# Opening phase: adaLN weight tiles moved to their own seven-slot staging ring, with the plan, semaphores, load order and warm-up transposes that go with it

A Trainium2 kernel in raw Bass, reviewed for correctness before it was run.

## The reference

~~~python
import math
import jax, jax.numpy as jnp
from jax import lax
import numpy as np
D_MODEL = 2048
BATCH = 1
SEQ = 256
DEPTH = 1
CHUNK = 64
Q_BLOCK = 128
MIX_WIDTH = D_MODEL
MLA_HEADS = 8
MLA_Q_RANK = 512
MLA_KV_RANK = 256
MLA_NOPE_DIM = 128
MLA_ROPE_DIM = 64
MLA_V_DIM = 128
FOX_HEADS = 8
FOX_HEAD_DIM = 128
D_FF = 5632
MACARON_WEIGHT = 0.5
ROPE_THETA = 10000.0
EPS = 1e-6
N_MOD = 9
FOX_WIDTH = FOX_HEADS * FOX_HEAD_DIM
IN_SIZES = (MLA_Q_RANK, MLA_KV_RANK, MLA_ROPE_DIM, FOX_WIDTH, FOX_WIDTH, FOX_WIDTH, FOX_HEADS)
IN_WIDTH = sum(IN_SIZES)
IN_OFFSETS = tuple(int(v) for v in np.cumsum(IN_SIZES)[:-1])
kernel_name = "hybrid_mla_fox_macaron_adaln_block"
def rmsnorm(x, g):
    xf = x.astype(jnp.float32)
    xf = xf * lax.rsqrt(jnp.mean(xf * xf, axis=-1, keepdims=True) + EPS)
    return xf.astype(x.dtype) * g
def modulate(h, shift, scale):
    return h * (1 + scale[:, None, :]) + shift[:, None, :]
def swiglu(h, w_gate, w_up, w_down):
    return (jax.nn.silu(h @ w_gate) * (h @ w_up)) @ w_down
def rotary(x, pos):
    half = x.shape[-1] // 2
    inv = ROPE_THETA ** (-jnp.arange(half, dtype=jnp.float32) / half)
    ang = pos.astype(jnp.float32)[:, None] * inv[None, :]
    cos = jnp.cos(ang)[None, :, None, :].astype(x.dtype)
    sin = jnp.sin(ang)[None, :, None, :].astype(x.dtype)
    x1, x2 = x[..., :half], x[..., half:]
    return jnp.concatenate([x1 * cos - x2 * sin, x1 * sin + x2 * cos], axis=-1)
def blocked_attention(q, k, v, scale, logit_fn):
    S = q.shape[1]
    outs = []
    for i in range(S // Q_BLOCK):
        q0 = i * Q_BLOCK
        kv_len = q0 + Q_BLOCK
        s = jnp.einsum('bqhd,bkhd->bhqk', q[:, q0:kv_len], k[:, :kv_len]).astype(jnp.float32) * scale
        p = jax.nn.softmax(logit_fn(s, q0, kv_len), axis=-1)
        outs.append(jnp.einsum('bhqk,bkhd->bqhd', p.astype(v.dtype), v[:, :kv_len]))
    return jnp.concatenate(outs, axis=1)
def chunk_causal_logits(s, q0, kv_len):
    t = q0 + jnp.arange(Q_BLOCK)
    src = jnp.arange(kv_len)
    mask = (src[None, :] // CHUNK) <= (t[:, None] // CHUNK)
    return jnp.where(mask[None, None], s, -jnp.inf)
def hybrid_mixer(h, pos, w_in, b_forget, g_q_a, w_uq, g_kv_a, w_ukv, w_o):
    B, S, _ = h.shape
    proj = h @ w_in
    q_a, kv_a, k_pe, fq, fk, fv, f_logit = jnp.split(proj, IN_OFFSETS, axis=-1)
    q = (rmsnorm(q_a, g_q_a) @ w_uq).reshape(B, S, MLA_HEADS, MLA_NOPE_DIM + MLA_ROPE_DIM)
    kv = (rmsnorm(kv_a, g_kv_a) @ w_ukv).reshape(B, S, MLA_HEADS, MLA_NOPE_DIM + MLA_V_DIM)
    k_nope, v_mla = kv[..., :MLA_NOPE_DIM], kv[..., MLA_NOPE_DIM:]
    q_mla = jnp.concatenate([q[..., :MLA_NOPE_DIM], rotary(q[..., MLA_NOPE_DIM:], pos)], axis=-1)
    k_rope = rotary(k_pe[:, :, None, :], pos)
    k_mla = jnp.concatenate(
        [k_nope, jnp.broadcast_to(k_rope, (B, S, MLA_HEADS, MLA_ROPE_DIM))], axis=-1)
    o_mla = blocked_attention(q_mla, k_mla, v_mla,
                              1.0 / math.sqrt(MLA_NOPE_DIM + MLA_ROPE_DIM), chunk_causal_logits)
    log_f = jax.nn.log_sigmoid((f_logit + b_forget).astype(jnp.float32))
    cum = jnp.cumsum(log_f, axis=1).transpose(0, 2, 1)
    def fox_logits(s, q0, kv_len):
        bias = cum[:, :, q0:kv_len, None] - cum[:, :, None, :kv_len]
        t = q0 + jnp.arange(Q_BLOCK)
        mask = jnp.arange(kv_len)[None, :] <= t[:, None]
        return jnp.where(mask[None, None], s + bias, -jnp.inf)
    o_fox = blocked_attention(fq.reshape(B, S, FOX_HEADS, FOX_HEAD_DIM),
                              fk.reshape(B, S, FOX_HEADS, FOX_HEAD_DIM),
                              fv.reshape(B, S, FOX_HEADS, FOX_HEAD_DIM),
                              1.0 / math.sqrt(FOX_HEAD_DIM), fox_logits)
    o = jnp.concatenate([o_mla.reshape(B, S, MLA_HEADS * MLA_V_DIM),
                         o_fox.reshape(B, S, FOX_WIDTH)], axis=-1)
    return o @ w_o
def setup_inputs(seed: int = 0) -> dict:
    key = jax.random.key(seed)
    ks = jax.random.split(key, 32)
    f32 = jnp.float32
    L, D = DEPTH, D_MODEL
    def w(k, shape, fan_in, mult=1.0):
        return jax.random.normal(k, shape, f32) * (mult * fan_in ** -0.5)
    def gain(k, dim):
        return 1.0 + 0.05 * jax.random.normal(k, (L, dim), f32)
    return {
        "x": jax.random.normal(ks[0], (BATCH, SEQ, D), f32),
        "c": jax.random.normal(ks[1], (BATCH, D), f32),
        "w_ada": w(ks[2], (L, D, N_MOD * D), D, 0.5),
        "b_ada": 0.02 * jax.random.normal(ks[3], (L, N_MOD * D), f32),
        "g_ffn1_pre": gain(ks[4], D),
        "g_ffn1_post": gain(ks[5], D),
        "w1_gate": w(ks[6], (L, D, D_FF), D),
        "w1_up": w(ks[7], (L, D, D_FF), D),
        "w1_down": w(ks[8], (L, D_FF, D), D_FF),
        "g_mix_pre": gain(ks[9], D),
        "g_mix_post": gain(ks[10], D),
        "w_in": w(ks[11], (L, D, IN_WIDTH), D),
        "b_forget": jax.random.uniform(ks[12], (L, FOX_HEADS), f32, 1.0, 4.0),
        "g_q_a": gain(ks[13], MLA_Q_RANK),
        "w_uq": w(ks[14], (L, MLA_Q_RANK, MLA_HEADS * (MLA_NOPE_DIM + MLA_ROPE_DIM)), MLA_Q_RANK),
        "g_kv_a": gain(ks[15], MLA_KV_RANK),
        "w_ukv": w(ks[16], (L, MLA_KV_RANK, MLA_HEADS * (MLA_NOPE_DIM + MLA_V_DIM)), MLA_KV_RANK),
        "w_o": w(ks[17], (L, MIX_WIDTH, D), MIX_WIDTH),
        "g_ffn2_pre": gain(ks[18], D),
        "g_ffn2_post": gain(ks[19], D),
        "w2_gate": w(ks[20], (L, D, D_FF), D),
        "w2_up": w(ks[21], (L, D, D_FF), D),
        "w2_down": w(ks[22], (L, D_FF, D), D_FF),
    }
def reference(x, c, w_ada, b_ada, g_ffn1_pre, g_ffn1_post, w1_gate, w1_up, w1_down,
              g_mix_pre, g_mix_post, w_in, b_forget, g_q_a, w_uq, g_kv_a, w_ukv, w_o,
              g_ffn2_pre, g_ffn2_post, w2_gate, w2_up, w2_down):
    pos = jnp.arange(x.shape[1])
    cond = jax.nn.silu(c)
    for l in range(DEPTH):
        mod = cond @ w_ada[l] + b_ada[l]
        sh1, sc1, gt1, sh2, sc2, gt2, sh3, sc3, gt3 = jnp.split(mod, N_MOD, axis=-1)
        h = modulate(rmsnorm(x, g_ffn1_pre[l]), sh1, sc1)
        y = rmsnorm(swiglu(h, w1_gate[l], w1_up[l], w1_down[l]), g_ffn1_post[l])
        x = x + MACARON_WEIGHT * gt1[:, None, :] * y
        h = modulate(rmsnorm(x, g_mix_pre[l]), sh2, sc2)
        y = hybrid_mixer(h, pos, w_in[l], b_forget[l], g_q_a[l], w_uq[l], g_kv_a[l], w_ukv[l], w_o[l])
        x = x + gt2[:, None, :] * rmsnorm(y, g_mix_post[l])
        h = modulate(rmsnorm(x, g_ffn2_pre[l]), sh3, sc3)
        y = rmsnorm(swiglu(h, w2_gate[l], w2_up[l], w2_down[l]), g_ffn2_post[l])
        x = x + MACARON_WEIGHT * gt3[:, None, :] * y
    return x
_drawn_inputs = setup_inputs
def setup_inputs(seed=0):
    import zlib
    import numpy as np
    out = dict(_drawn_inputs(seed))
    spreads = {}
    factors = {'g_ffn1_pre': 5.306,
     'g_ffn1_post': 6.992,
     'g_mix_pre': 3.447,
     'g_mix_post': 3.882,
     'g_q_a': 8.0,
     'g_kv_a': 6.447,
     'g_ffn2_pre': 5.647,
     'g_ffn2_post': 8.0}
    for name, (base, spread) in spreads.items():
        noise = np.random.default_rng([zlib.crc32(name.encode()), seed]).standard_normal(out[name].shape)
        drawn = base * np.exp(spread * noise) if base else spread * noise
        out[name] = __import__('jax').numpy.asarray(drawn.astype(out[name].dtype))
    for name, factor in factors.items():
        out[name] = (out[name] * factor).astype(out[name].dtype)
    return out
~~~

## The kernel before

This version passed the check below.

Parts that the change does not touch are left out, as marked.

~~~python
from contextlib import ExitStack
import numpy as np
import concourse.bass as bass
from concourse import mybir
F32 = mybir.dt.float32
F32R = mybir.dt.float32r
BF16 = mybir.dt.bfloat16
ALU = mybir.AluOpType
ACT = mybir.ActivationFunctionType
AX_X = mybir.AxisListType.X
P = 128
SEQ = 256
TT = SEQ // P
D = 2048
KD = D // P
FF = 5632
Q_RANK, KV_RANK = 512, 256
NOPE, ROPE, DV = 128, 64, 128
HEADS = 8
CHUNK = 64
EPS = 1e-6
N_MOD = 9
IN_WIDTH = Q_RANK + KV_RANK + ROPE + 3 * HEADS * P + HEADS
NB = 512
FB = FF // NB
DB = D // NB
QK = NOPE + ROPE
MLA_SCALE = float(QK) ** -0.5
FOX_SCALE = float(P) ** -0.5
MASKED = -1e38
C_ID, C_TRI, C_ONE = 0, P, 2 * P
C_COS, C_SIN = 3 * P, 3 * P + TT * ROPE // 2
C_ALL = 3 * P + TT * ROPE
G_PRE = {"ffn1": 144, "mix": 176, "ffn2": 208}
G_POST = {"ffn1": 160, "mix": 192, "ffn2": 224}
G_QA, G_KV = 240, 244
V_ROWS = 246
RING = 8
HI_RING = 4
OPEN = 8
OPEN_FF = OPEN // 2
def pattern(n_w, ada_after):
    seq = []
    for u in range(n_w):
        seq.append(("W", u))
        for _ in range(ada_after.count(u)):
            seq.append(("A", sum(k == "A" for k, _ in seq)))
    return seq
def woven(text):
    return [(kind, text[:n].count(kind)) for n, kind in enumerate(text)]
class Block:
    def __init__(self, at, seq, products, slot0=None):
        self.r, self.w, self.a, self.g, self.m = at["r"], at["w"], at["a"], at["g"], at["m"]
        self.seq = seq
# ... lines 55 to 71 left out
        return (self.a + u) // 8, (self.a + u) % 8
    def slot_of(self, u):
        return u // 8 if self.slot0 is None else (self.quarter(u)[0] - self.slot0) % 2
def make_plan():
    at = dict(r=0, w=0, a=0, g=0, m=0)
    pl = {}
    pl["pre"] = [Block(at, woven(text), 3 * OPEN * (e == 1)) for e, text in enumerate(
        (16 * "A", "AAAW" + 9 * "AW" + 2 * "AAW", 16 * "AW", 16 * "AW" + 4 * "W"))]
    gu_ada = pattern(16, [4, 5, 7, 8, 10, 11, 13, 14])
    gu = pattern(16, [])
    gu_ada0 = pattern(16, list(range(8, 16)))
    open_q = at["a"] // 8
    pl["gu1"] = [Block(at, woven(text), 2, open_q) for text in ("WWAWAW", "WWAWAW", "WWAWWA", "WWAWAW")]
    pl["gu1"] += [Block(at, gu_ada, 2) for b in range(OPEN_FF, FB)]
    pl["down1"] = [Block(at, pattern(22, list(range(4, 20))), 1) for n in range(DB)]
# ... lines 87 to 122 left out
def build(nc, A, const, out):
    pl, tp, taken, order = make_plan()
    ctx = ExitStack()
    with ctx:
        def sb(name, shape, dt=F32):
            return ctx.enter_context(nc.sbuf_tensor(name, shape, dt))
        def sem(name):
            return ctx.enter_context(nc.semaphore(name))
# ... lines 131 to 136 left out
        with nc.sbuf_tensor("raw", [P, RING, 2, NB], F32) as raw:
# ... lines 138 to 147 left out
        with ExitStack() as mix:
            def mx(name, shape, dt=F32):
                return mix.enter_context(nc.sbuf_tensor(name, shape, dt))
# ... lines 151 to 162 left out
            cumT = mx("cumT", [P, SEQ])
        chunk = SEQ
        with ExitStack() as start:
            start_acc = start.enter_context(nc.sbuf_tensor("start_acc", [P, 2, 2, NB], F32))
            start.enter_context(nc.sbuf_tensor("start_gap", [P, 8 * chunk], F32))
            part = [start.enter_context(nc.sbuf_tensor("part0", [P, OPEN_FF, TT, NB], F32))]
            start.enter_context(nc.sbuf_tensor("start_gap2", [P, (FF // P - 16) * chunk], F32))
            part.append(start.enter_context(nc.sbuf_tensor("part1", [P, OPEN_FF, TT, NB], F32)))
        hid_hi = sb("hid_hi", [P, FF // P, SEQ], F32R)
        hid_lo = sb("hid_lo", [P, FF // P, SEQ], F32R)
        cst = sb("cst", [P, C_ALL])
        msk = sb("msk", [P, 3, P], BF16)
        col = sb("col", [P, V_ROWS])
# ... lines 176 to 193 left out
        pair = [ctx.enter_context(nc.psum_tensor(f"pair{i}", [P, TT, NB], F32)) for i in range(2)]
        tps = ctx.enter_context(nc.psum_tensor("tps", [P, 2, NB], F32))
        mps = ctx.enter_context(nc.psum_tensor("mps", [P, 2, NB], F32))
# ... lines 197 to 221 left out
        xn_ready_a = sem("xn_ready_a")
        cols_full = sem("cols_full")
        setup = sem("setup")
        c_ready = sem("c_ready")
        gain_ready = sem("gain_ready")
        restored = sem("restored")
        rot_ready = sem("rot_ready")
        fz_v = sem("fz_v")
        fz_a = sem("fz_a")
        cum_full = sem("cum_full")
        cum_ready = sem("cum_ready")
        score_full = sem("score_full")
        nbias_ready = sem("nbias_ready")
        exp_ready = sem("exp_ready")
        prob_ready = sem("prob_ready")
        o_full = sem("o_full")
        ohi_ready = sem("ohi_ready")
        o_ready = sem("o_ready")
        SMALL = 16 * 7
        doubled = [pl["win"][1].r_of(u) for u in range(8)]
        def landed(r, i=0, per=0):
            extra = sum(q <= r and q % RING == r % RING for q in doubled)
            return 16 * (r // RING + 1 + extra) + (i * (16 * per // RING) if per else 0)
        def plus(n, i, per):
            return n + i * per if per else n
        N_X0, N_Y1, N_X1, N_QA, N_KV, N_YM, N_XM, N_Y2 = 0, 1, 3, 4, 5, 6, 8, 9
        SQ = {N_Y1: 0, N_QA: 8, N_KV: 10, N_YM: 12, N_Y2: 20}
        XSQ = {N_X0: 0, N_X1: 4, N_XM: 8}
        XN = {"ffn1": 0, "mix": DB, "ffn2": 2 * DB}
        HR = {"ffn1": 0, "mix": 8, "qa": 16, "kv": 18, "ffn2": 19}
        TH = {}
# ... lines 253 to 256 left out
        XB = D // 2
        DG = {"ffn1": 0, "mix": 4, "ffn2": 8}
        N_ATT = 2 * HEADS
        RUNS = {"gu1": ((OPEN_FF, FB - OPEN_FF),), "gu2": ((1, 1), (2, 2), (4, 1), (5, FB - 5))}
# ... lines 261 to 268 left out
        def _(sp):
            ada = A["w_ada"].rearrange("(p j) n -> p j n", j=KD)
            def load(r, src, n=NB, i=0, per=0, per_w=0, more=None):
                if r >= RING:
                    before = r - RING
                    assert not per or order[before:r] == order[before + per:r + per]
                    if order[before] == "W":
                        sp.wait_ge(w_used, plus(order[:before + 1].count("W"), i, per_w))
                    else:
                        sp.wait_ge(raw_used, plus(before + 1, i, per))
                sp.dma_start(raw[:, r % RING, :, 0:n], src).then_inc(raw_landed[r % RING], 16)
                if more is not None:
                    sp.dma_start(raw[:, r % RING, :, n:n + more.shape[2]], more).then_inc(raw_landed[r % RING], 16)
            def stream(b, unit, i=0, per=0, per_w=0, per_q=0):
                for n, (kind, u) in enumerate(b.seq):
                    if kind == "W":
# ... lines 285 to 296 left out
            both = A["w_ada"].rearrange("(p j) (v n) -> p j v n", j=KD, n=D)
            def start_unit(w):
                turn, at, half = w // (2 * OPEN), w // 2 % OPEN, w % 2
                v = A["w1_up" if at % 2 else "w1_gate"].rearrange("(k p) n -> p k n", p=P)
                k, c0 = 4 * turn + 2 * half, at // 2 * NB
                return v[:, k:k + 2, c0:c0 + NB], NB, None
            for e, b in enumerate(pl["pre"]):
                for n, (kind, u) in enumerate(b.seq):
                    if kind == "A":
                        load(b.r + n, both[:, u, 0:2, e * NB:(e + 1) * NB])
                    else:
                        load(b.r + n, start_unit(b.w + u)[0])
                    if e == 0 and n == 1:
                        for t in range(TT):
                            sp.dma_start(x[:, t, :], A["x"][t * P:(t + 1) * P, :]).then_inc(x_landed, 16)
            for b in pl["gu1"][:OPEN_FF]:
                stream(b, lambda u: start_unit(b.w + u))
            for f, gu, down in (("1", "gu1", "down1"), ("2", "gu2", "down2")):
                wg, wu, wd = A[f"w{f}_gate"], A[f"w{f}_up"], A[f"w{f}_down"]
                if f == "2":
                    stream(pl[gu][0], gate_up(wg, wu, 0))
# ... lines 318 to 332 left out
                for b in range(8):
                    if b == 1:
                        v = unit_of(w_in, kvn, kv0)
                        stream(pl["win"][1], lambda u: (v(u)[0], kvn, lg[:, 2 * u:2 * u + 2, IN_WIDTH - HEADS:IN_WIDTH]))
                        sp.wait_ge(w_used, pl["down1"][-1].w_end)
                        sp.dma_start(sel[:], const["sel"].rearrange("k (h p) -> k h p", h=HEADS)).then_inc(sel_landed, 16)
                    else:
                        at = 0 if b == 0 else Q_RANK + kvn + (b - 2) * NB
# ... lines 341 to 351 left out
            for n in range(4):
                t, c = n // 2, slice(n % 2 * XB, (n % 2 + 1) * XB)
                sp.wait_ge(x_ready, 4 * 2 + n + 1)
                sp.dma_start(out[t * P:(t + 1) * P, c], x[:, t, c]).then_inc(out_stored, 16)
            sp.wait_ge(out_stored, 16 * 4)
        @block.scalar
        def _(act):
            def hi_unit(b, u, i=0, per=0, per_w=0, n=NB):
                r, w = b.r_of(u), b.w + u
                act.wait_ge(raw_landed[r % RING], landed(r, i, per))
                if per or w >= HI_RING:
                    act.wait_ge(w_used, plus(w - HI_RING + 1, i, per_w))
                nc.scalar.activation(w_hi[:, w % HI_RING, :, 0:n], raw[:, r % RING, :, 0:n], ACT.Copy).then_inc(hi_ready, 1)
            def square_x(k, n):
                t, c = n // 2, slice(n % 2 * XB, (n % 2 + 1) * XB)
                if k == N_X0:
                    act.wait_ge(x_landed, 16 * TT)
                else:
                    act.wait_ge(x_ready, 4 * {N_X1: 0, N_XM: 1}[k] + n + 1)
# ... lines 371 to 375 left out
            def normalise(k, tiles=(1,)):
                act.wait_ge(ref_ready, k + 1)
                for h in range(DB):
                    c = slice(h * NB, (h + 1) * NB)
                    for t in tiles:
                        nc.scalar.activation(y[:, t, c], x[:, t, c], ACT.Copy,
                                             scale=rstd[:, t:t + 1]).then_inc(xn_ready_a if t else xn_ready, 1)
            def root(k, t=slice(0, TT)):
                act.wait_ge(ms_ready, k + 1)
                nc.scalar.activation(rstd[:, t], inv_ms[:, t], ACT.Sqrt).then_inc(rstd_ready, 1)
# ... lines 386 to 397 left out
            def modulate_piece(cp, name, h0, v):
                t0 = tp[name]
                if taken[t0 + cp][0] == "a":
# ... lines 401 to 403 left out
                    if name == "mod1":
                        act.wait_ge(gain_ready, cp // 2 + 1)
                    for c in range(2):
                        k, half = 2 * cp + c, slice(c * SEQ, (c + 1) * SEQ)
# ... lines 408 to 414 left out
            def silu(b, i=0, per_w=0, per_g=0, t_prev=None, per_t=0, w=8):
# ... lines 416 to 420 left out
                ins.then_inc(evac[b.g % 2], 1)
            def hi_hid(t0, c0, i=0, per_t=0):
                for k in range(2):
                    act.wait_ge(t_full, plus(t0 + k + 1, i, per_t))
# ... lines 425 to 438 left out
            def branch_end(b, k_y, half, k_x=None, following=None):
                warm_root()
                for t in range(TT):
# ... lines 442 to 446 left out
                    nc.scalar.activation(s[:, t, :], pair[b.g % 2][:, t, :], ACT.Square,
                                         accum_out=ssq[:, t, DB - 1:DB]).then_inc(sq_ready, 1)
                    root(k_y + t, slice(t, t + 1))
                    if k_x is not None and t == 0:
# ... lines 451 to 453 left out
                if k_x is not None:
# ... lines 455 to 459 left out
                    root(k_x)
            act.dma_start(c_col[:, 0, :], A["c"].rearrange("o (p j) -> (o p) j", j=KD)).then_inc(c_landed, 16)
            act.dma_start(cst[:], const["cst"]).then_inc(small_landed, 16)
            act.dma_start(y[:, 0, 2 * P:4 * P], const["masks"]).then_inc(small_landed, 16)
            act.dma_start(y[:, 0, 0:P], A["b_ada"].rearrange("(r c) -> r c", c=P)[0:P, :]).then_inc(small_landed, 16)
            act.dma_start(y[0:N_MOD * KD - P, 0, P:2 * P],
                          A["b_ada"].rearrange("(r c) -> r c", c=P)[P:, :]).then_inc(small_landed, 16)
            act.dma_start(y[N_MOD * KD - P:G_QA - P, 0, P:2 * P], const["gains"]).then_inc(small_landed, 16)
            act.dma_start(y[G_QA - P:V_ROWS - P, 0, P:2 * P], const["gains_a"]).then_inc(small_landed, 16)
            act.dma_start(fz[:, 0, 0, :], A["b_forget"].rearrange("(o h) -> o h", o=1).to_broadcast([P, HEADS])).then_inc(small_landed, 16)
            act.wait_ge(c_landed, 16)
            nc.scalar.activation(c_col[:, 1, :], c_col[:, 0, :], ACT.Silu).then_inc(c_ready, 1)
            for n in range(4):
                square_x(N_X0, n)
            root(N_X0)
            act.wait_ge(cols_full, 1)
# ... lines 476 to 478 left out
                hi_unit(b, u)
            def put_back(v):
                act.drain()
                for t in range(TT):
                    ins = nc.scalar.activation(pair[v % 2][:, t, :], partial(v)[:, t, :], ACT.Copy)
                ins.then_inc(restored, 1)
            modulate_piece(0, "mod1", HR["ffn1"], 0)
            start_hi(0)
            modulate_piece(1, "mod1", HR["ffn1"], 0)
            for w in range(1, 4):
                start_hi(w)
            for v in range(4 * OPEN):
                turn, at = v // OPEN, v % OPEN
                if v < 4 * OPEN - 2:
                    start_hi(2 * v + 4)
                    start_hi(2 * v + 5)
                if turn < 3 and at == OPEN - 3:
# ... lines 496 to 511 left out
            for f, gu, down in (("1", "gu1", "down1"), ("2", "gu2", "down2")):
# ... lines 513 to 560 left out
                for n in range(1, 8):
                    for u in range(8):
# ... lines 563 to 566 left out
                        if (n, u) == (4, 2):
                            act.wait_ge(fz_v, 1)
                            nc.scalar.activation(fz[:, 3], fz[:, 2], ACT.Exp, scale=-1.0).then_inc(fz_a, 1)
                        if (n, u) == (5, 1):
                            act.wait_ge(fz_v, 2)
                            nc.scalar.activation(fz[:, 4], fz[:, 3], ACT.Ln).then_inc(fz_a, 1)
                        if u == 4:
                            if n == 1:
# ... lines 575 to 652 left out
        def _(dve):
            def lo_unit(b, u, i=0, per=0, per_w=0, n=NB):
                r, w = b.r_of(u), b.w + u
                dve.wait_ge(hi_ready, plus(w + 1, i, per_w))
                nc.vector.tensor_tensor(w_lo[:, r % RING, :, 0:n], raw[:, r % RING, :, 0:n],
                                        w_hi[:, w % HI_RING, :, 0:n], ALU.subtract).then_inc(raw_used, 1)
            def ada_unit(b, n, a, i=0, per=0):
                r, q, (_, j0) = b.r + n, b.slot_of(a), b.quarter(a)
                if j0:
                    dve.drain()
                dve.wait_ge(raw_landed[r % RING], landed(r, i, per))
                for k in range(2):
                    j = 2 * j0 + k
# ... lines 666 to 668 left out
                    if j == 0:
                        ins = nc.vector.tensor_scalar(total, raw[:, r % RING, k, :], c_col[:, 1, j:j + 1],
                                                      None, ALU.mult)
                    else:
                        ins = nc.vector.scalar_tensor_tensor(total, raw[:, r % RING, k, :], c_col[:, 1, j:j + 1],
                                                             total, ALU.mult, ALU.add)
                ins.then_inc(raw_used, 1)
            def start_ada(b, n, j, e):
                r, total = b.r + n, start_acc[:, e % 2]
                dve.wait_ge(raw_landed[r % RING], landed(r))
                if j == 0:
                    ins = nc.vector.tensor_scalar(total, raw[:, r % RING], c_col[:, 1, 0:1], None, ALU.mult)
                else:
                    dve.drain()
                    ins = nc.vector.scalar_tensor_tensor(total, raw[:, r % RING], c_col[:, 1, j:j + 1],
                                                         total, ALU.mult, ALU.add)
                ins.then_inc(raw_used, 1)
            def run(b, tasks=None, i=0, per=0, per_w=0, start=0, stop=None, n=NB, before=None):
                a = b.seq.index(("W", start)) if start else 0
                z = b.seq.index(("W", stop)) if stop else len(b.seq)
                for at in range(a, z):
                    kind, u = b.seq[at]
                    if kind == "A":
                        ada_unit(b, at, u, i, per)
# ... lines 693 to 695 left out
                    if tasks and u in tasks:
                        tasks[u]()
                    lo_unit(b, u, i, per, per_w, n)
            def mod_columns(b, i=0, per_q=0):
                k, c0 = DB * len(b.sums), plus(DB * b.sums[0], i, DB * per_q)
                dve.wait_ge(sum_ready, plus(b.m + 1, i, int(per_q > 0)))
                if b in pl["pre"]:
                    c0 = DB * pl["pre"].index(b)
                    of = lambda v: v[:, 0:2 * KD].rearrange("p (v k) -> p v k", v=2)[:, :, c0:c0 + DB]
                    nc.vector.tensor_tensor(of(mod), mps[:, 0, 0:k].rearrange("p (v k) -> p v k", v=2), of(col),
                                            ALU.add).then_inc(mod_ready, 1)
                    return
                for j in range(len(b.sums)):
                    nc.vector.tensor_reduce(ada_sum[:, j * DB:(j + 1) * DB],
                                            mps[:, j, :].rearrange("p (c k) -> p c k", c=DB), AX_X, ALU.add)
                dve.drain()
                nc.vector.tensor_tensor(mod[:, bass.ds(c0, k)], ada_sum[:, 0:k], col[:, bass.ds(c0, k)],
                                        ALU.add).then_inc(mod_ready, 1)
            def power(k, width, columns, t=slice(0, TT)):
                if k in XSQ:
                    dve.wait_ge(xsq_ready, XSQ[k] + TT * columns)
# ... lines 717 to 726 left out
                nc.vector.reciprocal(inv_ms[:, t], ms[:, t]).then_inc(ms_ready, 1)
            def refine(k, t=slice(0, TT)):
                dve.wait_ge(rstd_ready, k + 1)
                r, v, m = rstd[:, t], newton[:, t], ms[:, t]
# ... lines 731 to 733 left out
                dve.drain()
                nc.vector.scalar_tensor_tensor(r, v, 1.5, r, ALU.add, ALU.mult).then_inc(ref_ready, 1)
                dve.drain()
            def normalise_tile0(k):
                refine(k)
                for h in range(DB):
                    c = slice(h * NB, (h + 1) * NB)
                    nc.vector.tensor_scalar(y[:, 0, c], x[:, 0, c], rstd[:, 0:1], None, ALU.mult).then_inc(xn_ready, 1)
            def lo_piece(th, cp, dst_hi, dst_lo):
                dve.wait_ge(t_hi, TH[th] + cp + 1)
                nc.vector.tensor_tensor(dst_lo[:, 2 * cp:2 * cp + 2, :],
# ... lines 745 to 758 left out
            def modulate(name, shift, b):
# ... lines 760 to 781 left out
                run(b, start=6)
            def gain_columns(v, pre):
                nc.vector.scalar_tensor_tensor(a_col[:], mod[:, (v + 1) * KD:(v + 2) * KD], 1.0,
                                               col[:, pre:pre + KD], ALU.add, ALU.mult)
                dve.drain()
                return mod[:, v * KD:(v + 1) * KD]
            def gate_columns(v, post, weight):
                nc.vector.scalar_tensor_tensor(g_col[:], mod[:, v * KD:(v + 1) * KD], weight,
                                               col[:, post:post + KD], ALU.mult, ALU.mult)
                dve.drain()
            def diagonals(j, place, free=None):
                if free is not None:
                    dve.wait_ge(t_full, free + 1)
# ... lines 795 to 798 left out
            def hidden(b, i=0, per_w=0, per_g=0):
# ... lines 800 to 804 left out
                ins.then_inc(evac[g % 2], 1)
            def lo_hid(t0, th0, c0, i=0, per_t=0):
                for k in range(2):
                    dve.wait_ge(t_hi, plus(th0 + k + 1, i, per_t))
# ... lines 809 to 820 left out
            def branch_end(b, k, gate, gate_fill, following=None):
                for t in range(TT):
# ... lines 823 to 826 left out
                    for h in range(2):
                        c = slice(h * XB, (h + 1) * XB)
                        nc.vector.scalar_tensor_tensor(x[:, t, c], y[:, t, c], rstd[:, of_t], x[:, t, c],
                                                       ALU.mult, ALU.add).then_inc(x_ready, 1)
                    if following is not None:
                        lo_unit(following, t)
            pre = pl["pre"]
            dve.wait_ge(c_ready, 1)
            def small_tiles():
                dve.wait_ge(small_landed, SMALL)
                nc.vector.tensor_copy(msk[:, 0, :], ident)
                nc.vector.tensor_copy(msk[:, 1:3, :], y[:, 0, 2 * P:4 * P].rearrange("p (m q) -> p m q", m=2))
                dve.wait_ge(cols_full, 1)
                nc.vector.tensor_copy(col[:], mps[:, 1, 0:V_ROWS]).then_inc(setup, 1)
                dve.wait_ge(setup, 1)
            for n in range(16):
                if n == 2:
                    small_tiles()
                if n == 6:
                    power(N_X0, D, 2)
                if n == 7:
                    refine(N_X0)
                start_ada(pre[0], n, n, 0)
            def quarter_columns(e):
                mod_columns(pre[e])
                dve.drain()
                k = slice(DB * e, DB * (e + 1))
                nc.vector.scalar_tensor_tensor(a_col[:, k], mod[:, KD:2 * KD][:, k], 1.0,
                                               col[:, G_PRE["ffn1"]:G_PRE["ffn1"] + KD][:, k],
                                               ALU.add, ALU.mult).then_inc(gain_ready, 1)
                dve.drain()
            for e in range(1, 4):
                for n, (kind, u) in enumerate(pre[e].seq):
                    turn, place = divmod(pre[e].w + u, 2 * OPEN)
                    if e == 1 and (kind, u) == ("A", 2):
                        quarter_columns(0)
                    if kind == "A":
                        start_ada(pre[e], n, u, e)
                        continue
                    if place < 2 and turn == 0:
                        lo_piece("mod1", place, h_hi, h_lo)
                    if place == 0 and turn:
                        lo_piece("mod1", 2 * turn, h_hi, h_lo)
                        lo_piece("mod1", 2 * turn + 1, h_hi, h_lo)
                    if place == 2 * OPEN - 2:
                        quarter_columns(turn + 1)
                    lo_unit(pre[e], u)
            lo_piece("mod1", 6, h_hi, h_lo)
            lo_piece("mod1", 7, h_hi, h_lo)
            for n, b in enumerate(pl["gu1"][:OPEN_FF]):
                run(b, {3: lambda: hidden(pl["gu1"][n - 1])} if n else None)
                if n:
                    lo_hid(tp["hid1"] + 2 * (n - 1), TH["hid1"] + 2 * (n - 1), 4 * (n - 1))
            for f, gu, down in (("1", "gu1", "down1"), ("2", "gu2", "down2")):
# ... lines 881 to 928 left out
                def take_qa():
                    b = win[0]
                    refine(N_QA)
                    for t in range(TT):
                        ins = nc.vector.tensor_scalar(y[:, t, 0:Q_RANK], pair[b.g % 2][:, t, :], rstd[:, t:t + 1],
                                                      None, ALU.mult)
                    ins.then_inc(evac[b.g % 2], 1)
                def take_kv():
                    b = win[1]
                    bank = pair[b.g % 2]
                    nc.vector.tensor_copy(kpe[:, 0], bank[:, :, KV_RANK:KV_RANK + ROPE])
                    nc.vector.tensor_tensor(fz[:, 1], bank[:, :, KV_RANK + ROPE:KV_RANK + ROPE + HEADS],
                                            fz[:, 0, 0:1, :].to_broadcast([P, TT, HEADS]), ALU.add)
                    refine(N_KV)
                    for t in range(TT):
                        ins = nc.vector.tensor_scalar(y[:, t, Q_RANK:Q_RANK + KV_RANK], bank[:, t, 0:KV_RANK],
                                                      rstd[:, t:t + 1], None, ALU.mult)
# ... lines 946 to 968 left out
                def before_unit(n, u):
# ... lines 970 to 1005 left out
                    if (n, u) == (4, 5):
                        dve.wait_ge(fz_a, 1)
                        nc.vector.tensor_scalar(fz[:, 3], fz[:, 3], 1.0, None, ALU.add).then_inc(fz_v, 1)
                    if (n, u) == (5, 4):
                        dve.wait_ge(fz_a, 2)
                        nc.vector.scalar_tensor_tensor(fz[:, 4], fz[:, 1], 0.0, fz[:, 4], ALU.min,
                                                       ALU.subtract).then_inc(fz_v, 1)
                    if (n, u) == (6, 3):
                        dve.wait_ge(cum_full, 1)
                        nc.vector.tensor_copy(cumT[0:HEADS, :], mps[0:HEADS, 1, 0:SEQ]).then_inc(cum_ready, 1)
                for n in range(1, 8):
                    run(win[n], n=KV_RANK + ROPE + HEADS if n == 1 else NB, before=lambda u: before_unit(n, u))
# ... lines 1018 to 1036 left out
                for n in range(N_ATT + 6):
                    if n < N_ATT:
# ... lines 1039 to 1046 left out
                        nc.vector.tensor_scalar(nbias[:, n % 2, :], nmax[:, n % 2, :],
                                                -(FOX_SCALE if n < HEADS else MLA_SCALE), None,
                                                ALU.mult).then_inc(nbias_ready, 1)
                    m = n - 2
                    if 0 <= m < N_ATT:
# ... lines 1052 to 1086 left out
        def _(pe):
            def tile_products(b, u, t, lhs_hi, lhs_lo, k0, g, first, last, n=NB, added=False):
# ... lines 1089 to 1097 left out
                return ins
            def unit(b, u, lhs_hi, lhs_lo, k0, g, first, last, i=0, per=0, per_w=0, n=NB, added=False):
                pe.wait_ge(raw_used, plus(b.r_of(u) + 1, i, per))
                for t in range(TT):
                    ins = tile_products(b, u, t, lhs_hi, lhs_lo, k0, g, first, last, n, added)
                ins.then_inc(w_used, 1)
            def skewed_units(b, lhs_hi, lhs_lo, chunk_of, i=0, per=0):
                for t in range(TT):
                    for u in range(b.nw - 4, b.nw):
                        if t == 0:
                            pe.wait_ge(raw_used, plus(b.r_of(u) + 1, i, per))
                        ins = tile_products(b, u, t, lhs_hi, lhs_lo, chunk_of(u), b.g, False, u == b.nw - 1)
                        if t:
# ... lines 1111 to 1116 left out
            def fill_free(n):
                if n >= 2:
                    who, count = taken[n - 2]
                    pe.wait_ge(t_taken[who], count)
            def transposes(n, parts, free=True):
                if free:
                    fill_free(n)
# ... lines 1124 to 1132 left out
            def turn_ahead(n, k, u):
                for cp in ((0, 1, 2) if u == 0 else (u + 2,)):
                    if cp < 8:
                        turn_x(n, k, cp)
            def turn_s(n, free=True):
                for k in range(2):
                    transposes(n + k, [s[:, t, c * P:(c + 1) * P] for c in (2 * k, 2 * k + 1) for t in range(TT)], free)
            def sum_columns(b, i=0, per=0, per_m=0, start=None):
                pe.wait_ge(raw_used, plus(b.r_sums(), i, per))
                if per_m or b.m:
                    pe.wait_ge(mod_ready, plus(b.m, i, per_m))
                for k in range(DB * len(b.sums)):
                    c = slice((k % 4) * P, (k % 4 + 1) * P)
                    if start is None:
                        ins = nc.tensor.transpose(mps[:, k // 4, c], acc[:, b.slots[k // 4], c], ident)
                        continue
                    ins = nc.tensor.matmul(mps[:, 0, k:k + 1], start[:, k // 4, c], ones[:, 0:1], start=True, stop=True)
                ins.then_inc(sum_ready, 1)
            def gate_rows(t0, dg0, places):
                for j in range(DB):
                    pe.wait_ge(dg_ready, dg0 + j + 1)
                    fill_free(t0 + j)
                    nc.tensor.matmul(tps[:, (t0 + j) % 2, :], ones, places[j],
                                     start=True, stop=True).then_inc(t_full, 1)
            def gate_up(b, i=0, per=0, per_w=0, per_g=0, ready=None, after=None, ahead=None):
                for u in range(16):
                    if ahead is not None:
# ... lines 1160 to 1166 left out
                    if after is not None and u == 2:
                        after()
            pe.wait_ge(small_landed, SMALL)
            nc.tensor.transpose(mps[:, 1, 0:P], y[:, 0, 0:P], ident)
            rest = V_ROWS - P
            nc.tensor.transpose(mps[:, 1, P:V_ROWS], y[0:rest, 0, P:2 * P], cst[0:rest, 0:rest]).then_inc(cols_full, 1)
            pre = pl["pre"]
            turn_x(tp["mod1"], XN["ffn1"], 0)
            sum_columns(pre[0], start=start_acc[:, 0])
            turn_x(tp["mod1"], XN["ffn1"], 1)
            for v in range(4 * OPEN):
                turn, at = v // OPEN, v % OPEN
                if turn == 0:
                    bank_free(v)
                else:
                    pe.wait_ge(restored, v - OPEN + 1)
                for half in range(2):
                    b, u = start_weight(2 * v + half)
                    if at == 0:
                        pe.wait_ge(h_ready, HR["ffn1"] + 2 * turn + half + 1)
                    unit(b, u, h_hi, h_lo, 4 * turn + 2 * half, v, turn == 0 and half == 0, half == 1, added=turn > 0)
                if turn < 3 and at == 1:
                    for cp in (2 * turn + 2, 2 * turn + 3):
                        turn_x(tp["mod1"], XN["ffn1"], cp)
                if turn < 3 and at == OPEN - 3:
                    sum_columns(pre[turn + 1], start=start_acc[:, (turn + 1) % 2])
                if turn == 3 and at % 2 == 0 and at:
                    pe.wait_ge(evac[1], v // 2)
                    turn_s(tp["hid1"] + at - 2)
            sum_columns(pl["gu1"][OPEN_FF - 1])
            for f, gu, down in (("1", "gu1", "down1"), ("2", "gu2", "down2")):
                first, t0 = pl[gu][0], tp["hid" + f]
# ... lines 1199 to 1219 left out
                for n, b in enumerate(pl[down]):
                    bank_free(b.g)
                    for u in range(18 if n == DB - 1 else 22):
                        if n == 0 and u == 20:
                            pe.wait_ge(t_taken[who], count)
                        unit(b, u, hid_hi, hid_lo, 2 * u, b.g, u == 0, u == 21)
                    if n == DB - 1:
# ... lines 1227 to 1232 left out
                for n, b in enumerate(win):
                    bank_free(b.g)
                    for u in range(8):
# ... lines 1236 to 1240 left out
                        if n and u == (7 if n <= 3 else 5):
# ... lines 1242 to 1256 left out
                            if n == 5:
# ... lines 1258 to 1261 left out
                                nc.tensor.matmul(mps[0:HEADS, 1, P:SEQ], lf[1], tri, start=False,
                                                 stop=True).then_inc(cum_full, 1)
                    if b.sums:
                        sum_columns(b)
# ... lines 1266 to 1287 left out
                pe.wait_ge(cum_ready, 1)
                pe.wait_ge(mod_ready, pl["win"][-1].m + 1)
                def scores(n):
                    bank = pair[(n % 4) // 2][:, n % 2, :]
# ... lines 1292 to 1308 left out
                def outputs(m):
# ... lines 1310 to 1320 left out
                    nc.tensor.matmul(o[:, P:SEQ], v[0], pt[:, P:2 * P], start=True, stop=False)
                    nc.tensor.matmul(o[:, P:SEQ], v[1], pt[:, 2 * P:3 * P], start=False, stop=True).then_inc(o_full, 1)
                wo = pl["wo"]
                def rows_of_wo(u):
# ... lines 1325 to 1327 left out
                for n in range(N_ATT + 5):
                    if n < N_ATT:
                        if n == HEADS:
                            who, count = taken[tp["qr"] + 3]
                            pe.wait_ge(t_taken[who], count)
                        scores(n)
                    m = n - 3
# ... lines 1335 to 1356 left out
_NAMES = ["x", "c", "w_ada", "b_ada", "w1_gate", "w1_up", "w1_down", "w_in", "b_forget", "w_uq", "w_ukv", "w_o",
# ... lines 1358 to 1377 left out
def kernel(**inputs):
# ... lines 1379 to 1382 left out
    def given(name, a):
        a = np.ascontiguousarray(a)
        arrays[f"in_{name}"] = a
        return nc.dram_tensor(f"in_{name}", a.shape, F32, kind="ExternalInput").ap()
    A = {}
# ... lines 1388 to 1399 left out
    out = nc.dram_tensor("out", (SEQ, D), F32, kind="ExternalOutput").ap()
# ... lines 1401 to 1404 left out
~~~

## The change

The opening streams the first two adaLN column groups beside the first FFN weights. This version gives the 64 adaLN tiles their own SBUF ring in space that was an unused gap between the saved partial sums, so in the `pre` block the weight ring `raw` carries only weights. One interleaving, `WOVEN`, drives both the load queue and the Vector engine. The small-constant wait drops the forget bias, and TensorE runs dummy transposes so that its clock is warm when the first products start.

~~~diff
--- before.py
+++ after.py
@@ -36,10 +36,12 @@
 G_QA, G_KV = 240, 244
 V_ROWS = 246
 RING = 8
 HI_RING = 4
+START_RING = 7
 OPEN = 8
 OPEN_FF = OPEN // 2
+WOVEN = "WW" + 6 * "AAW" + 4 * "AW" + 16 * "AW" + 16 * "AW" + 4 * "W"
 def pattern(n_w, ada_after):
     seq = []
     for u in range(n_w):
         seq.append(("W", u))
@@ -74,10 +76,10 @@
         return u // 8 if self.slot0 is None else (self.quarter(u)[0] - self.slot0) % 2
 def make_plan():
     at = dict(r=0, w=0, a=0, g=0, m=0)
     pl = {}
-    pl["pre"] = [Block(at, woven(text), 3 * OPEN * (e == 1)) for e, text in enumerate(
-        (16 * "A", "AAAW" + 9 * "AW" + 2 * "AAW", 16 * "AW", 16 * "AW" + 4 * "W"))]
+    pl["pre"] = [Block(at, woven(WOVEN.count("W") * "W"), 3 * OPEN)]
+    at["a"] += 2 * KD * DB // 2
     gu_ada = pattern(16, [4, 5, 7, 8, 10, 11, 13, 14])
     gu = pattern(16, [])
     gu_ada0 = pattern(16, list(range(8, 16)))
     open_q = at["a"] // 8
@@ -165,9 +167,9 @@
         with ExitStack() as start:
             start_acc = start.enter_context(nc.sbuf_tensor("start_acc", [P, 2, 2, NB], F32))
             start.enter_context(nc.sbuf_tensor("start_gap", [P, 8 * chunk], F32))
             part = [start.enter_context(nc.sbuf_tensor("part0", [P, OPEN_FF, TT, NB], F32))]
-            start.enter_context(nc.sbuf_tensor("start_gap2", [P, (FF // P - 16) * chunk], F32))
+            start_raw = start.enter_context(nc.sbuf_tensor("start_raw", [P, START_RING, 2, NB], F32))
             part.append(start.enter_context(nc.sbuf_tensor("part1", [P, OPEN_FF, TT, NB], F32)))
         hid_hi = sb("hid_hi", [P, FF // P, SEQ], F32R)
         hid_lo = sb("hid_lo", [P, FF // P, SEQ], F32R)
         cst = sb("cst", [P, C_ALL])
@@ -224,8 +226,12 @@
         setup = sem("setup")
         c_ready = sem("c_ready")
         gain_ready = sem("gain_ready")
         restored = sem("restored")
+        start_landed = [sem(f"start_landed{i}") for i in range(START_RING)]
+        start_used = sem("start_used")
+        start_sum = sem("start_sum")
+        forget_landed = sem("forget_landed")
         rot_ready = sem("rot_ready")
         fz_v = sem("fz_v")
         fz_a = sem("fz_a")
         cum_full = sem("cum_full")
@@ -236,9 +242,9 @@
         prob_ready = sem("prob_ready")
         o_full = sem("o_full")
         ohi_ready = sem("ohi_ready")
         o_ready = sem("o_ready")
-        SMALL = 16 * 7
+        SMALL = 16 * 6
         doubled = [pl["win"][1].r_of(u) for u in range(8)]
         def landed(r, i=0, per=0):
             extra = sum(q <= r and q % RING == r % RING for q in doubled)
             return 16 * (r // RING + 1 + extra) + (i * (16 * per // RING) if per else 0)
@@ -299,17 +305,24 @@
                 turn, at, half = w // (2 * OPEN), w // 2 % OPEN, w % 2
                 v = A["w1_up" if at % 2 else "w1_gate"].rearrange("(k p) n -> p k n", p=P)
                 k, c0 = 4 * turn + 2 * half, at // 2 * NB
                 return v[:, k:k + 2, c0:c0 + NB], NB, None
-            for e, b in enumerate(pl["pre"]):
-                for n, (kind, u) in enumerate(b.seq):
-                    if kind == "A":
-                        load(b.r + n, both[:, u, 0:2, e * NB:(e + 1) * NB])
-                    else:
-                        load(b.r + n, start_unit(b.w + u)[0])
-                    if e == 0 and n == 1:
-                        for t in range(TT):
-                            sp.dma_start(x[:, t, :], A["x"][t * P:(t + 1) * P, :]).then_inc(x_landed, 16)
+            def load_start(n):
+                e, j = divmod(n, KD)
+                if n >= START_RING:
+                    sp.wait_ge(start_used, n - START_RING + 1)
+                sp.dma_start(start_raw[:, n % START_RING],
+                             both[:, j, 0:2, e * NB:(e + 1) * NB]).then_inc(start_landed[n % START_RING], 16)
+            for n in range(KD):
+                load_start(n)
+                if n == 4:
+                    for t in range(TT):
+                        sp.dma_start(x[:, t, :], A["x"][t * P:(t + 1) * P, :]).then_inc(x_landed, 16)
+            for kind, n in woven(WOVEN):
+                if kind == "A":
+                    load_start(KD + n)
+                else:
+                    load(n, start_unit(n)[0])
             for b in pl["gu1"][:OPEN_FF]:
                 stream(b, lambda u: start_unit(b.w + u))
             for f, gu, down in (("1", "gu1", "down1"), ("2", "gu2", "down2")):
                 wg, wu, wd = A[f"w{f}_gate"], A[f"w{f}_up"], A[f"w{f}_down"]
@@ -465,9 +478,9 @@
             act.dma_start(y[0:N_MOD * KD - P, 0, P:2 * P],
                           A["b_ada"].rearrange("(r c) -> r c", c=P)[P:, :]).then_inc(small_landed, 16)
             act.dma_start(y[N_MOD * KD - P:G_QA - P, 0, P:2 * P], const["gains"]).then_inc(small_landed, 16)
             act.dma_start(y[G_QA - P:V_ROWS - P, 0, P:2 * P], const["gains_a"]).then_inc(small_landed, 16)
-            act.dma_start(fz[:, 0, 0, :], A["b_forget"].rearrange("(o h) -> o h", o=1).to_broadcast([P, HEADS])).then_inc(small_landed, 16)
+            act.dma_start(fz[:, 0, 0, :], A["b_forget"].rearrange("(o h) -> o h", o=1).to_broadcast([P, HEADS])).then_inc(forget_landed, 16)
             act.wait_ge(c_landed, 16)
             nc.scalar.activation(c_col[:, 1, :], c_col[:, 0, :], ACT.Silu).then_inc(c_ready, 1)
             for n in range(4):
                 square_x(N_X0, n)
@@ -481,13 +494,14 @@
                 act.drain()
                 for t in range(TT):
                     ins = nc.scalar.activation(pair[v % 2][:, t, :], partial(v)[:, t, :], ACT.Copy)
                 ins.then_inc(restored, 1)
+            start_hi(0)
             modulate_piece(0, "mod1", HR["ffn1"], 0)
-            start_hi(0)
+            start_hi(1)
             modulate_piece(1, "mod1", HR["ffn1"], 0)
-            for w in range(1, 4):
-                start_hi(w)
+            start_hi(2)
+            start_hi(3)
             for v in range(4 * OPEN):
                 turn, at = v // OPEN, v % OPEN
                 if v < 4 * OPEN - 2:
                     start_hi(2 * v + 4)
@@ -672,18 +686,18 @@
                     else:
                         ins = nc.vector.scalar_tensor_tensor(total, raw[:, r % RING, k, :], c_col[:, 1, j:j + 1],
                                                              total, ALU.mult, ALU.add)
                 ins.then_inc(raw_used, 1)
-            def start_ada(b, n, j, e):
-                r, total = b.r + n, start_acc[:, e % 2]
-                dve.wait_ge(raw_landed[r % RING], landed(r))
+            def start_ada(n):
+                e, j = divmod(n, KD)
+                tile, total = start_raw[:, n % START_RING], start_acc[:, e % 2]
+                dve.wait_ge(start_landed[n % START_RING], 16 * (n // START_RING + 1))
                 if j == 0:
-                    ins = nc.vector.tensor_scalar(total, raw[:, r % RING], c_col[:, 1, 0:1], None, ALU.mult)
+                    ins = nc.vector.tensor_scalar(total, tile, c_col[:, 1, 0:1], None, ALU.mult)
                 else:
                     dve.drain()
-                    ins = nc.vector.scalar_tensor_tensor(total, raw[:, r % RING], c_col[:, 1, j:j + 1],
-                                                         total, ALU.mult, ALU.add)
-                ins.then_inc(raw_used, 1)
+                    ins = nc.vector.scalar_tensor_tensor(total, tile, c_col[:, 1, j:j + 1], total, ALU.mult, ALU.add)
+                ins.then_inc(start_used, 1)
             def run(b, tasks=None, i=0, per=0, per_w=0, start=0, stop=None, n=NB, before=None):
                 a = b.seq.index(("W", start)) if start else 0
                 z = b.seq.index(("W", stop)) if stop else len(b.seq)
                 for at in range(a, z):
@@ -698,14 +712,8 @@
                     lo_unit(b, u, i, per, per_w, n)
             def mod_columns(b, i=0, per_q=0):
                 k, c0 = DB * len(b.sums), plus(DB * b.sums[0], i, DB * per_q)
                 dve.wait_ge(sum_ready, plus(b.m + 1, i, int(per_q > 0)))
-                if b in pl["pre"]:
-                    c0 = DB * pl["pre"].index(b)
-                    of = lambda v: v[:, 0:2 * KD].rearrange("p (v k) -> p v k", v=2)[:, :, c0:c0 + DB]
-                    nc.vector.tensor_tensor(of(mod), mps[:, 0, 0:k].rearrange("p (v k) -> p v k", v=2), of(col),
-                                            ALU.add).then_inc(mod_ready, 1)
-                    return
                 for j in range(len(b.sums)):
                     nc.vector.tensor_reduce(ada_sum[:, j * DB:(j + 1) * DB],
                                             mps[:, j, :].rearrange("p (c k) -> p c k", c=DB), AX_X, ALU.add)
                 dve.drain()
@@ -829,49 +837,49 @@
                         nc.vector.scalar_tensor_tensor(x[:, t, c], y[:, t, c], rstd[:, of_t], x[:, t, c],
                                                        ALU.mult, ALU.add).then_inc(x_ready, 1)
                     if following is not None:
                         lo_unit(following, t)
-            pre = pl["pre"]
+            pre = pl["pre"][0]
             dve.wait_ge(c_ready, 1)
             def small_tiles():
                 dve.wait_ge(small_landed, SMALL)
                 nc.vector.tensor_copy(msk[:, 0, :], ident)
                 nc.vector.tensor_copy(msk[:, 1:3, :], y[:, 0, 2 * P:4 * P].rearrange("p (m q) -> p m q", m=2))
                 dve.wait_ge(cols_full, 1)
                 nc.vector.tensor_copy(col[:], mps[:, 1, 0:V_ROWS]).then_inc(setup, 1)
                 dve.wait_ge(setup, 1)
-            for n in range(16):
-                if n == 2:
+            for n in range(KD):
+                if n == 5:
                     small_tiles()
-                if n == 6:
+                if n == 9:
                     power(N_X0, D, 2)
-                if n == 7:
+                if n == 10:
                     refine(N_X0)
-                start_ada(pre[0], n, n, 0)
+                start_ada(n)
             def quarter_columns(e):
-                mod_columns(pre[e])
+                dve.wait_ge(start_sum, e + 1)
+                k = slice(DB * e, DB * (e + 1))
+                of = lambda v: v[:, 0:2 * KD].rearrange("p (v k) -> p v k", v=2)[:, :, k]
+                nc.vector.tensor_tensor(of(mod), mps[:, 0, 0:2 * DB].rearrange("p (v k) -> p v k", v=2), of(col), ALU.add)
                 dve.drain()
-                k = slice(DB * e, DB * (e + 1))
                 nc.vector.scalar_tensor_tensor(a_col[:, k], mod[:, KD:2 * KD][:, k], 1.0,
                                                col[:, G_PRE["ffn1"]:G_PRE["ffn1"] + KD][:, k],
                                                ALU.add, ALU.mult).then_inc(gain_ready, 1)
                 dve.drain()
-            for e in range(1, 4):
-                for n, (kind, u) in enumerate(pre[e].seq):
-                    turn, place = divmod(pre[e].w + u, 2 * OPEN)
-                    if e == 1 and (kind, u) == ("A", 2):
-                        quarter_columns(0)
-                    if kind == "A":
-                        start_ada(pre[e], n, u, e)
-                        continue
-                    if place < 2 and turn == 0:
-                        lo_piece("mod1", place, h_hi, h_lo)
-                    if place == 0 and turn:
-                        lo_piece("mod1", 2 * turn, h_hi, h_lo)
-                        lo_piece("mod1", 2 * turn + 1, h_hi, h_lo)
-                    if place == 2 * OPEN - 2:
-                        quarter_columns(turn + 1)
-                    lo_unit(pre[e], u)
+            quarter_columns(0)
+            for kind, n in woven(WOVEN):
+                if kind == "A":
+                    start_ada(KD + n)
+                    continue
+                turn, place = divmod(n, 2 * OPEN)
+                if place == 0 and turn:
+                    lo_piece("mod1", 2 * turn, h_hi, h_lo)
+                    lo_piece("mod1", 2 * turn + 1, h_hi, h_lo)
+                if place == 2 * OPEN - 2:
+                    quarter_columns(turn + 1)
+                lo_unit(pre, n)
+                if turn == 0 and place < 2:
+                    lo_piece("mod1", place, h_hi, h_lo)
             lo_piece("mod1", 6, h_hi, h_lo)
             lo_piece("mod1", 7, h_hi, h_lo)
             for n, b in enumerate(pl["gu1"][:OPEN_FF]):
                 run(b, {3: lambda: hidden(pl["gu1"][n - 1])} if n else None)
@@ -935,8 +943,9 @@
                     ins.then_inc(evac[b.g % 2], 1)
                 def take_kv():
                     b = win[1]
                     bank = pair[b.g % 2]
+                    dve.wait_ge(forget_landed, 16)
                     nc.vector.tensor_copy(kpe[:, 0], bank[:, :, KV_RANK:KV_RANK + ROPE])
                     nc.vector.tensor_tensor(fz[:, 1], bank[:, :, KV_RANK + ROPE:KV_RANK + ROPE + HEADS],
                                             fz[:, 0, 0:1, :].to_broadcast([P, TT, HEADS]), ALU.add)
                     refine(N_KV)
@@ -1136,18 +1145,27 @@
                         turn_x(n, k, cp)
             def turn_s(n, free=True):
                 for k in range(2):
                     transposes(n + k, [s[:, t, c * P:(c + 1) * P] for c in (2 * k, 2 * k + 1) for t in range(TT)], free)
-            def sum_columns(b, i=0, per=0, per_m=0, start=None):
+            def start_columns(e):
+                pe.wait_ge(start_used, KD * (e + 1))
+                if e:
+                    pe.wait_ge(gain_ready, e)
+                for k in range(2 * DB):
+                    c = slice((k % 4) * P, (k % 4 + 1) * P)
+                    ins = nc.tensor.matmul(mps[:, 0, k:k + 1], start_acc[:, e % 2, k // 4, c], ones[:, 0:1],
+                                           start=True, stop=True)
+                ins.then_inc(start_sum, 1)
+            def keep_warm(n):
+                for k in range(n):
+                    nc.tensor.transpose(mps[:, 1, 0:P], ident, ident)
+            def sum_columns(b, i=0, per=0, per_m=0):
                 pe.wait_ge(raw_used, plus(b.r_sums(), i, per))
                 if per_m or b.m:
                     pe.wait_ge(mod_ready, plus(b.m, i, per_m))
                 for k in range(DB * len(b.sums)):
                     c = slice((k % 4) * P, (k % 4 + 1) * P)
-                    if start is None:
-                        ins = nc.tensor.transpose(mps[:, k // 4, c], acc[:, b.slots[k // 4], c], ident)
-                        continue
-                    ins = nc.tensor.matmul(mps[:, 0, k:k + 1], start[:, k // 4, c], ones[:, 0:1], start=True, stop=True)
+                    ins = nc.tensor.transpose(mps[:, k // 4, c], acc[:, b.slots[k // 4], c], ident)
                 ins.then_inc(sum_ready, 1)
             def gate_rows(t0, dg0, places):
                 for j in range(DB):
                     pe.wait_ge(dg_ready, dg0 + j + 1)
@@ -1169,12 +1187,15 @@
             pe.wait_ge(small_landed, SMALL)
             nc.tensor.transpose(mps[:, 1, 0:P], y[:, 0, 0:P], ident)
             rest = V_ROWS - P
             nc.tensor.transpose(mps[:, 1, P:V_ROWS], y[0:rest, 0, P:2 * P], cst[0:rest, 0:rest]).then_inc(cols_full, 1)
-            pre = pl["pre"]
             turn_x(tp["mod1"], XN["ffn1"], 0)
-            sum_columns(pre[0], start=start_acc[:, 0])
+            pe.wait_ge(setup, 1)
+            pe.wait_ge(start_used, KD - 3)
+            keep_warm(16)
+            start_columns(0)
             turn_x(tp["mod1"], XN["ffn1"], 1)
+            keep_warm(20)
             for v in range(4 * OPEN):
                 turn, at = v // OPEN, v % OPEN
                 if turn == 0:
                     bank_free(v)
@@ -1188,9 +1209,9 @@
                 if turn < 3 and at == 1:
                     for cp in (2 * turn + 2, 2 * turn + 3):
                         turn_x(tp["mod1"], XN["ffn1"], cp)
                 if turn < 3 and at == OPEN - 3:
-                    sum_columns(pre[turn + 1], start=start_acc[:, (turn + 1) % 2])
+                    start_columns(turn + 1)
                 if turn == 3 and at % 2 == 0 and at:
                     pe.wait_ge(evac[1], v // 2)
                     turn_s(tp["hid1"] + at - 2)
             sum_columns(pl["gu1"][OPEN_FF - 1])
~~~

## The check

The check is the build for the chip, then a run in the instruction-level simulator with its race detector on. The run must end, and the outputs must be finite and agree with the reference within bounds. The ways it can end:

A. it passes
B. a data race: two accesses to the same memory (SBUF, PSUM or DRAM) that nothing orders, a PSUM bank conflict among them
C. a semaphore race: a wait that different increments can meet, or an increment or clear that is not ordered with a wait and can change what the wait sees
D. deadlock or hang: instructions wait on each other for ever, whether the build finds the cycle, the simulator stops, or the run times out
E. NaN or inf turns up in an output or on the way
F. wrong values: finite, but they differ from the reference by more than the check allows
G. a read of memory that was never written or still holds another tile's data, or an access out of bounds
H. the build refuses the kernel: no space, an operand or instruction that the hardware rules do not allow, or a check of the builder such as low-precision accumulation
I. the chip stops the program with an error

## The review, before the run

**Space of `start_raw`.** The tile is 7·2·512 = 7168 floats, and the gap it replaces was (44−16)·256 = 7168. `part1` therefore stays where it was. Taking the hid tensors to start where `start_acc` does, the ring covers `hid_hi` chunks 32–43 and `hid_lo` chunks 0–15.
- `hid_lo` is written by `lo_hid` on Vector, which is also the ring's only reader, and the drains in `quarter_columns(3)` stand between the last read and that write.
- `hid_hi` 32 and up is written by Scalar much later. It follows PE work that comes after `start_used` ≥ 64.

**Ring protocol.** Load n waits `start_used` ≥ n−6, which means `start_ada(n-7)` has finished reading. The reader waits `16 * (n // START_RING + 1)` on a per-slot semaphore, so one DMA per semaphore is in flight. `WOVEN` has 12+4+16+16 = 48 A and 2+6+4+16+16+4 = 48 W. With the first 16 tiles that makes 64 A, and the 48 W fill three turns of 16.

**`start_acc`, two halves.**
- Group 2 reuses half 0 from tile 32, after `quarter_columns(0)` waited `start_sum` ≥ 1.
- Group 3 reuses half 1 from tile 48, just before W28. `quarter_columns(1)` at W14 has waited `start_sum` ≥ 2 by then.
- PE waits `KD * (e + 1)` before it reads.

**PSUM `mps`.**
- Bank 0: `start_columns(e)` waits `gain_ready` ≥ e, which follows the Vector read of the previous group.
- `sum_columns(pl["gu1"][OPEN_FF - 1])` now has m = 0 and so skips `mod_ready`. It still waits on `raw_used` for units after W46, and the last `quarter_columns` read precedes those on Vector, with a drain. It is ordered.
- Bank 1: `keep_warm` overwrites the transposed columns only after `setup`, which the copy to `col` increments. Vector reads bank 0 while the second batch writes bank 1, so there is no collision.

**Deadlock.**
- Before W0, load 15 needs `start_used` ≥ 9. `power` and `refine` run at n = 9 and 10 and need only earlier Scalar work.
- W0: `start_hi(0)`, `modulate_piece(0)`, `start_hi(1)`, `modulate_piece(1)` on Scalar match `lo_unit`, `lo_piece`, `lo_unit`, `lo_piece` on Vector.
- `start_columns(1)` follows unit 11, and the sixteenth woven A precedes W11. Groups 2 and 3 do the same at units 27 and 43.
- Vector stops at W14 for `start_sum` 2. PE needs nothing past W11 to give it.
- Scalar's pieces 2 and 3 wait `gain_ready` 2 after `start_hi(15)`, so Vector already has the high halves it needs to reach W14.
- The SP queue waits only on A tiles seven back and W units eight back. Vector consumes in the same order.

**Plan counters.** The pre block's r falls from 112 to 48. Both are multiples of 8, so later `r % RING` slots and loop alignment hold. `at["a"]` is advanced by 64, so `open_q` stays 8 and the next sums land at column 32. `g` still advances by 24. `sum_ready` and `mod_ready` both lose the four opening steps, and the visible waits derive from `b.m`.

**Small loads.** Six DMAs remain on `small_landed`, matching 16·6. The forget bias has its own semaphore, awaited in `take_kv` before `fz[:, 0]` is read. Staging in `y` is safe: Scalar waits `cols_full`, and `ref_ready` follows `small_tiles`.

**Numerics and initial data.** The sums, their order and the dtypes are unchanged. Every ring slot is loaded before it is read. RAW on `total` and `mod` keeps its drains, which matters because the Trainium skill (VectorE: DVE Perf Modes) reports stale same-engine reads when nothing separates writer and reader.

**Least trust.** The omitted helpers deserve it: `start_weight` must find units in the single pre block, and the scratch written by `square_x` must not lie in the old gap. `s`, at 2·512 floats, fits one 1024-wide half of x exactly, and `start_weight` already had to skip a block with no W. Neither gives evidence of a fault.

A 87%, B 4%, C 1%, D 3%, E 0.5%, F 1.5%, G 1%, H 1.5%, I 0.5%.

Forecast: A

## The result

The version passed the check. It also gave the right result on a Trainium2 chip.

## Why

No run with a part left out is shown. The pass decides the outcome; the reasons below are read from the code, and every slip named is not run.

**The new ring.** `load_start(n)` waits `start_used, n - START_RING + 1`, so tile n is loaded only after `start_ada(n - 7)` has finished reading that slot. The reader waits `16 * (n // START_RING + 1)` on the slot's own semaphore, so only one load per semaphore is in flight. Waiting for one count less would let a load land in a tile still being read.

**Its space.** `start_raw` is 7·2·512 = 7168 floats, exactly the 28·256 of the old gap, so `part1` keeps its place. If the hid tensors start where `start_acc` does, the bytes return later as hid chunks, which are written after the ring's last read. `hid_lo` is written by the engine that reads the ring, after the drains in `quarter_columns(3)`. An eighth slot would have moved `part1`.

**Two accumulators.** `WOVEN` places woven A15 before W11, A31 before W27 and A47 before W43. `start_columns(1)`, `(2)` and `(3)` follow units 11, 27 and 43, and wait for 32, 48 and 64 tiles. Vector first rewrites half 0 at tile 32, after `quarter_columns(0)`. It first rewrites half 1 at tile 48, before W28 and after the W14 call that waited `start_sum` ≥ 2. Had group 3 begun before W14, it would have overwritten sums that nothing showed PE had read.

**PSUM bank 0 of `mps`.** `pe.wait_ge(gain_ready, e)` keeps PE off the bank until Vector has read the previous group. The read of `mps` comes first, then `dve.drain()`, then the increment. The same drain makes `mod` safe for `a_col` and for the engine that waits on `gain_ready`. With the plan now starting at m = 0, `sum_columns(pl["gu1"][OPEN_FF - 1])` no longer waits on `mod_ready`. It is ordered by `raw_used` instead: that count runs past the 48 opening units, and `quarter_columns(3)` comes before W46 on Vector.

**PSUM bank 1.** `keep_warm` overwrites the columns that `small_tiles` copies to `col`. Two waits protect them. `setup` does so directly. `start_used, KD - 3` does so too, since `start_ada(12)` is issued after `small_tiles` has itself waited on `setup`. Either alone would do. Without both, the order would rest on the waits inside `turn_x`, which are left out.

**Staging in `y`.** `small_tiles` runs at n == 5 and `refine(N_X0)` at n == 10. Scalar's `normalise` waits `ref_ready`, so the masks have been read first. Moving `small_tiles` after `refine(N_X0)` would let the normalised rows overwrite them.

**No cycle.** On SP, the load of W8 stands before woven A13 and waits for PE's unit 0. That unit needs `lo_unit(pre, 0)` and `lo_piece` 0, both of which Vector issues before any woven A. On Vector, W14 waits for `start_sum` 2. PE sends it after unit 11, whose low half Vector issued earlier. Scalar stops for `gain_ready` 2 only after `start_hi(15)`, so it has already produced what Vector needs to reach W14.

**Counters.** r falls from 112 to 48, both multiples of 8. `at["a"]` still advances by 64 and g by 24. Six loads match `SMALL = 16 * 6`, and `take_kv` waits `forget_landed`.

The evidence does not settle whether `keep_warm` saves any time, nor the contents of `start_weight`, `r_sums` and the rest of `square_x`, which are left out; the pass only shows that they fit.

## On a chip

The check counts a PSUM bank conflict as a race, and it passed; a run on a Trainium2 chip also gave the right result. Neither shows whether `keep_warm` warms the clock. The Trainium skill (TensorE: Matmul & The Clock Gate) reports that transpose mode does not count as PE-busy in the same way, and no timing is shown.

## The review in hindsight

The forecast was right. The deciding step was counting `WOVEN` against the three `start_columns` calls: "the sixteenth woven A precedes W11. Groups 2 and 3 do the same at units 27 and 43". That closed the main deadlock suspicion; the waits on `start_sum` closed the accumulator reuse. Spotting that `sum_columns` for the last opening block "now has m = 0 and so skips `mod_ready`", and finding `raw_used` as the substitute order, closed the subtlest PSUM hazard.

Two steps were thinner than they read. The deadlock line "Vector consumes in the same order" did not carry the W8 load through PE's unit 0 and `lo_piece` 0, though these lines are visible and close it. The remark that `s` "fits one 1024-wide half of x exactly" rests on an inferred shape and does not show where `square_x` writes its scratch.

## What to carry to other kernels

When one staging ring is split in two, recount every semaphore the old ring carried. Check both the waits that became too large and the waits that a lowered counter now skips, and find what orders those accesses instead. When one interleaving string drives a load queue and a consumer, count the position of each group's last tile against the unit after which another engine waits for it. When dummy work writes a PSUM bank, name the last real reader of that bank and the wait that follows it.
